# A change to a kernel

A Trainium2 kernel in raw Bass. Each change is traced through the code before it is run; then its result is given, and at the end why.

## The inputs

From the reference program:

~~~python
D_MODEL = 1024
BATCH = 1
SEQ = 512
DEPTH = 1
DEC_BATCH = 8
DEC_SEQ = 1
PAST_LEN = 4096
PAGE_SIZE = 128
MLSTM_HEADS = 4
MLSTM_WIDTH = D_MODEL
MLSTM_HEAD_DIM = MLSTM_WIDTH // MLSTM_HEADS
CHUNK = 128
S5_WIDTH = D_MODEL // 2
S5_GROUP = 16
S5_GROUPS = S5_WIDTH // S5_GROUP
S5_STATE = 64
D_FF = -(-(8 * D_MODEL) // (3 * 256)) * 256
P_TOTAL = 4 * MLSTM_WIDTH + 2 * MLSTM_HEADS + S5_WIDTH + 2 * D_MODEL
EPS = 1e-6
kernel_name = "mlstm_s5_gated_hybrid_step"
~~~

The reference program's inputs, by name, type and shape:

~~~text
x_prompt: float32 [1, 512, 1024]
x_sample: float32 [8, 1, 1024]
state_mlstm_C: float32 [1, 8, 4, 256, 256]
state_mlstm_n: float32 [1, 8, 4, 256]
state_mlstm_m: float32 [1, 8, 4]
state_s5_re: float32 [1, 8, 32, 64]
state_s5_im: float32 [1, 8, 32, 64]
norm_mix_g: float32 [1, 1024]
w_in: float32 [1, 1024, 6664]
b_in: float32 [1, 6664]
mlstm_norm_g: float32 [1, 1024]
w_a: float32 [1, 1024, 1024]
s5_A_re: float32 [1, 32, 64]
s5_A_im: float32 [1, 32, 64]
s5_log_dt: float32 [1, 32]
s5_B_re: float32 [1, 32, 64, 16]
s5_B_im: float32 [1, 32, 64, 16]
s5_C_re: float32 [1, 32, 16, 64]
s5_C_im: float32 [1, 32, 16, 64]
s5_D: float32 [1, 512]
w_glu: float32 [1, 512, 512]
b_glu: float32 [1, 512]
w_b: float32 [1, 512, 1024]
w_out: float32 [1, 1024, 1024]
norm_ffn_g: float32 [1, 1024]
w_ff1: float32 [1, 1024, 2816]
w_ff3: float32 [1, 1024, 2816]
w_ff2: float32 [1, 2816, 1024]
norm_final_g: float32 [1024]
~~~

## The kernel

This version passes the check below. Parts that the changes do not touch are left out, as marked.

~~~python
from contextlib import ExitStack
import concourse.bass as bass
from concourse import mybir
F32 = mybir.dt.float32
F32R = mybir.dt.float32r
ALU = mybir.AluOpType
ACT = mybir.ActivationFunctionType
P = 128
D = 1024
KC = D // P
SEQ, NS = 512, 8
T = SEQ + NS
HALVES = ((0, 256), (256, 264))
H, DH = 4, 256
NE = DH // P
SC = SEQ // P
F_TILES = 22
L = 8
NB = SEQ // L
LEVELS = 6
PAIRS = 4
NCOL = 1 + NB + NS
# ... lines 23 to 55 left out
    def plus(self, k):
        return At(self.static + k, self.coef, self.i)
# ... lines 58 to 81 left out
    def add(self, ins):
        ins.then_inc(self.sem, 1)
        self.n += 1
    def settle(self):
        self.eng.wait_ge(self.sem, self.n if self.i is None else self.coef * self.i + self.n)
    def do(self, ins):
        self.add(ins)
        self.settle()
def build(nc, wst, xt, small, apar, vbias, c0, y_o, cp_o, mp_o, s5p_o, cs_o, ns_o, ms_o, s5s_o):
    v_scr = nc.dram_tensor("v_scratch", (NS, DH), F32, kind="Internal").ap()
# ... lines 92 to 94 left out
    with ctx:
        def sem(name):
            return ctx.enter_context(nc.semaphore(name))
        cursor = [-(-nc.sbuf_base // 64) * 64]
        def sb(name, shape, dt=F32, at=None, pad=0):
            n = 4
            for d in shape[1:]:
                n *= d
            if at is not None:
                assert at + n <= nc.sbuf_usable_end
                return nc.alloc_sbuf_tensor_at(name, shape, dt, offset=at)
            t = nc.alloc_sbuf_tensor_at(name, shape, dt, offset=cursor[0])
            cursor[0] += -(-(n + pad) // 64) * 64
            return t
# ... lines 109 to 120 left out
        HH = sb("h_high", [P, KC, T], F32R)
        HL = sb("h_low", [P, KC, T], F32R)
        YS = sb("s5_out", [P, 4, T])
        at_small = cursor[0]
# ... lines 125 to 129 left out
        BPs = sb("bbar_p", [P, 2, P // 4 * PAIRS])
        Kb = sb("conv_kernels", [P, L, P])
        at_ba = cursor[0]
        BA = sb("b_abar", [P, 2, L, P])
        CA = sb("c_abar", [P, 2, L + 1, P])
        assert cursor[0] - at_ba >= 2 * 4 * 4 * T
        S = sb("s5_state", [P, 2, PAIRS, NCOL])
        S1 = sb("s5_tmp1", [P, 2, PAIRS, NB])
        S2 = sb("s5_tmp2", [P, 2, PAIRS, NB])
        pt = [sb(f"pool_tmp{k}", [P, 4 * P]) for k in range(2)]
        vS = sb("v_samples", [P, DH], pad=1536)
        s5p = sb("s5_prompt_out", [P, 2, 16])
        at_wt = cursor[0]
        Wt = sb("attn_weights", [P, SC, SEQ])
        KS = sb("k_scaled", [P, SC, DH])
        V = sb("V", [P, SC, DH + 1], pad=256)
        assert cursor[0] - at_wt >= 4 * KC * T
        at_kt = cursor[0]
        kT = sb("kT", [P, NE, T])
        qT = sb("qT", [P, NE, T])
        vb = sb("v_bias", [P, DH])
        at_os = cursor[0]
        oS = sb("o_gate", [P, NE, T])
        HO = sb("head_h", [P, NE, T])
        emt = sb("exp_minus_m", [P, SEQ])
        CO = sb("c_prompt_out", [P, NE, DH + 1])
        spl = sb("sample_small", [P, 5, NE * NS])
        st = sb("s5_sample_tmp", [P, 2, 2 * PAIRS * NS])
        wk4 = sb("wk_columns", [P, SC])
        m_out = sb("m_out", [H, 1 + NS])
        a_tile = sb("abar_tile", [P, 2, 3, 64 + PAIRS])
# ... lines 161 to 171 stand in the diff
            return sm[:, SM[name][0]:SM[name][1]]
        def par_of(h, name):
            return hp[:, h, HP[name][0]:HP[name][1]]
        def hpv(name):
            return hp[:, :, HP[name][0]:HP[name][1]]
        ident = smv("ident")
        s0 = smv("s0").rearrange("p (c g b) -> p c g b", c=2, b=NS)
# ... lines 179 to 183 left out
        xsq = [sb(f"x_sq{k}", [P, T], at=at_wt + 2112 * k) for k in range(2)]
        xg = [sb(f"x_scaled{k}", [P, T], at=at_wt + 2112 * (2 + k)) for k in range(2)]
        rx = sb("x_rstd", [P, T], at=at_wt + 2112 * 4)
# ... lines 187 to 190 left out
        sel = sb("sel_rows", [H, H, P], at=at_wt + 10560)
        r24 = sb("sample_gates", [H, 24], at=at_wt + 10560 + 2048)
        av = sb("a_row", [H, SEQ], at=at_wt + 10560 + 2048 + 128)
        HAf = sb("heads_out", [P, KC, T], at=at_wt)
        X1 = sb("x_residual", [P, KC, T], at=at_wt)
# ... lines 196 to 202 left out
        at_late = cursor[0] = at_kt + 4 * 4 * T
# ... lines 204 to 206 left out
        assert cursor[0] <= nc.sbuf_usable_end, ("late", cursor[0])
# ... lines 208 to 224 left out
        Q = ctx.enter_context(nc.psum_tensor("Q", [P, 4, 512], F32))
        A, B = 0, 2
# ... lines 227 to 237 left out
        pow_ready, f_ready, bbar_ready = sem("pow_ready"), sem("f_ready"), sem("bbar_ready")
        dve_own, act_own, pool_own = sem("dve_own"), sem("act_own"), sem("pool_own")
        u_ready, k0_ready, k1_ready, q0_ready, q1_ready = (sem(n) for n in ("u_ready", "k0_ready", "k1_ready", "q0_ready", "q1_ready"))
        built_ba, baq_act, baq_pool, uq_ready = sem("built_ba"), sem("baq_act"), sem("baq_pool"), sem("uq_ready")
        built = sem("built")
        conv_done, conv_used = sem("conv_done"), sem("conv_used")
        x_done = sem("x_done")
        x_used = sem("x_used")
        scanned = sem("scanned")
        mb_out, mb_first, mb_in, exp_ready, w_ready = (sem(n) for n in ("mb_out", "mb_first", "mb_in", "exp_ready", "w_ready"))
        vb_in, v_ready = sem("vb_in"), sem("v_ready")
        scores_done, s_ready = sem("scores_done"), sem("s_ready")
        o0_ready, o1_ready = sem("o0_ready"), sem("o1_ready")
        num_done, den_abs, h_ready, qn_ready = sem("num_done"), sem("den_abs"), sem("h_ready"), sem("qn_ready")
        kt_done, ks_ready, c_done, co_ready = sem("kt_done"), sem("ks_ready"), sem("c_done"), sem("co_ready")
        y_done, y_raw, ys_ready = sem("y_done"), sem("y_raw"), sem("ys_ready")
        c_in, vs_out, vb_spread, c_scaled, c_new = sem("c_in"), sem("vs_out"), sem("vb_spread"), sem("c_scaled"), sem("c_new")
# ... lines 255 to 259 left out
        small_out, ha_in, x1_in = sem("small_out"), sem("ha_in"), sem("x1_in")
# ... lines 261 to 284 left out
        def _(act):
# ... lines 286 to 290 left out
            def after(n):
                act.wait_ge(unit_done, n.val(1, 1))
                high(n.plus(RING))
# ... lines 294 to 314 left out
            act.activation(rx[:, 0:256], G[:, B, 0:256], ACT.Sqrt, bias=eps[:, 0:1], scale=1.0 / D).then_inc(rx_root, 1)
            act.activation(rx[:, 256:T], G[:, B + 1, 0:264], ACT.Sqrt, bias=eps[:, 0:1], scale=1.0 / D).then_inc(rx_root, 1)
            for k in range(KC):
                act.wait_ge(xg_ready, k + 1)
                copy(HH[:, k, :], xg[k % 2][:]).then_inc(hh_ready, 1)
            after(At(0))
# ... lines 321 to 324 left out
            after(At(N_MIX))
            after(At(N_MIX + 1))
            after(At(N_MIX + 2))
# ... lines 328 to 330 left out
            after(At(N_MIX + 3))
            act.wait_ge(mb_out, 16)
            act.dma_start(MB[:].rearrange("p c t -> p (c t)"), mb_scr[0].rearrange("c t -> (c t)").partition_broadcast(P)).then_inc(mb_first, 16)
            after(At(N_MIX + 4))
            def glu(m):
                if m % 2 == 1:
                    after(At(N_GLU + m // 2))
                else:
                    act.wait_ge(glu_sig, m // 2 + 1)
                pair = A if m % 2 == 0 else B
# ... lines 341 to 343 left out
            def gelu(h):
                act.wait_ge(y_raw, h + 1)
                act.activation(YS[:, h, :], YS[:, h, :], ACT.Gelu_apprx_tanh).then_inc(ys_ready, 1)
            def body(h):
                n = At(N_MIX + PER_HEAD * h)
                act.wait_ge(built_ba, h + 1)
# ... lines 350 to 356 stand in the diff
                last.then_inc(baq_act, 1)
                if h == 0:
                    act.wait_ge(gates_ready, 1)
                    act.wait_ge(mb_first, 16)
                else:
                    act.wait_ge(ha_ready, h)
                    act.wait_ge(mb_in, 16 * h)
                act.activation(emt[:], MB[:, 1, :], ACT.Exp, scale=-1.0)
                for j in range(SC):
                    last = act.activation(Wt[:, j, P * j:SEQ], MB[:, 0, P * j:SEQ], ACT.Exp,
                                          bias=par_of(h, "acol")[:, j:j + 1], scale=-1.0)
# ... lines 368 to 373 stand in the diff
                act.activation(oS[:, 0, 0:256], G[:, B, 0:256], ACT.Sigmoid, bias=par_of(h, "bias")[:, 5:6])
                act.activation(oS[:, 0, 256:T], G[:, B + 1, 0:264], ACT.Sigmoid, bias=par_of(h, "bias")[:, 5:6]).then_inc(o0_ready, 1)
                high(n.plus(7 + RING))
                act.wait_ge(c_in, 16 * h + 16)
# ... lines 378 to 385 stand in the diff
                    last = copy(KS[:, j, :], G[:, B + j // 2, 256 * (j % 2):256 * (j % 2) + 256], scale=wk4[:, j:j + 1])
                last.then_inc(ks_ready, 1)
                act.wait_ge(unit_done, n.val(1, 9))
                act.activation(oS[:, 1, 0:256], G[:, A, 0:256], ACT.Sigmoid, bias=par_of(h, "bias")[:, 6:7])
                act.activation(oS[:, 1, 256:T], G[:, A + 1, 0:264], ACT.Sigmoid, bias=par_of(h, "bias")[:, 6:7]).then_inc(o1_ready, 1)
                high(n.plus(8 + RING))
                act.wait_ge(conv_done, h + 1)
                for jj in range(PAIRS):
                    r = slice(32 * jj, 32 * jj + 32)
                    last = copy(Kb[r, :, r], Q[r, 3, 0:256].rearrange("p (d c) -> p d c", d=L))
                last.then_inc(conv_used, 1)
                act.wait_ge(x_done, h + 1)
                for c in range(2):
                    last = copy(S[:, c, :, 1:NCOL].rearrange("p (b j) n -> p b j n", b=2),
                                G[:, B:B + 2, 0:288].rearrange("p b (j c n) -> p b j c n", j=2, c=2)[:, :, :, c, :])
                last.then_inc(x_used, 1)
                act.wait_ge(c_done, h + 1)
                if h >= 1:
                    act.wait_ge(co_out, 16 * h)
                for d in range(NE):
                    last = copy(CO[:, d, :], G[:, A + d, 0:DH + 1])
# ... lines 407 to 425 stand in the diff
            act.wait_ge(ys_ready, H)
            act.wait_ge(y_done, H)
            for m in range(4):
                copy(YH[:, m, :], YS[:, m, :]).then_inc(yh_ready, 1)
            glu(0)
# ... lines 431 to 439 left out
            for m, n in steps(act, KC, PER_MERGE, 3, N_MERGE, peel=1):
                act.wait_ge(curb, m.val(1, 1))
                for g, (t, ready) in enumerate(((t1, gate1_ready), (t2, gate2_ready))):
                    act.wait_ge(unit_done, n.val(1, 2 * g + 1))
                    act.wait_ge(ml_ready, m.val(1, 1))
                    act.activation(t[:, 0:256], G[:, A, 0:256], ACT.Sigmoid, bias=cur_b[:, g:g + 1])
                    act.activation(t[:, 256:T], G[:, A + 1, 0:264], ACT.Sigmoid, bias=cur_b[:, g:g + 1]).then_inc(ready, 1)
                    high(n.plus(2 * g + RING))
                    after(n.plus(2 * g + 1))
# ... lines 449 to 455 left out
            for m, n in steps(act, KC, 1, 3, N_OUT):
                after(n)
# ... lines 458 to 461 left out
                copy(HH[:, bass.ds(m.val(), 1), :], xs[0][:].unsqueeze(1)).then_inc(xfh_ready, 1)
            act.wait_ge(fsq_summed, 1)
            act.activation(fr[:, 0:256], Q[:, 2, 0:256], ACT.Sqrt, bias=eps[:, 0:1], scale=1.0 / D)
            act.activation(fr[:, 256:T], Q[:, 3, 0:264], ACT.Sqrt, bias=eps[:, 0:1], scale=1.0 / D).then_inc(fr_root, 1)
            for f, n in steps(act, F_TILES, 2, 3, N_FF):
                after(n)
                act.wait_ge(ffa_ready, f.val(1, 2))
                act.activation(ff_a[0][:], ff_a[0][:], ACT.Silu).then_inc(ffa_silu, 1)
                after(n.plus(1))
                act.wait_ge(hid_raw, f.val(1, 1))
                copy(HIDH[:, bass.ds(f.val(), 1), :], ff_b[0][:].unsqueeze(1)).then_inc(hidh_ready, 1)
            for m, n in steps(act, KC, 3, 2, N_DOWN, loops=3):
                for j in range(3):
                    if m.i is not None or m.static < KC - 1:
                        after(n.plus(j))
# ... lines 477 to 481 left out
            act.activation(fr[:, 256:T], Q[:, 3, 0:264], ACT.Sqrt, bias=eps[:, 0:1], scale=1.0 / D).then_inc(fin_root, 1)
# ... lines 483 to 487 left out
        def _(pool):
# ... lines 489 to 492 left out
            def add(o, a, b):
                own.do(tt(o, a, b, ALU.add))
# ... lines 495 to 500 left out
            pool.memset(S[:, :, :, 0:1], 0.0).then_inc(s5_params, 1)
# ... lines 502 to 540 left out
            def build_ba(i):
# ... lines 542 to 544 left out
                for lev, w in enumerate((1, 2, 4)):
# ... lines 546 to 559 left out
                    else:
                        tt(o_im, f0, f1, ALU.add).then_inc(built_ba, 1)
            def build_ca(i):
                csrc = [CR.rearrange("p (t n) -> p t n", t=4), CN[:].rearrange("p (t n) -> p t n", t=4)]
                for c in range(2):
                    own.do(pool.tensor_copy(CA[:, c, 0:1, :], csrc[c][:, bass.ds(i, 1), :]))
                for lev, a, o, w in ((0, 0, 1, 1), (1, 0, 2, 2), (2, 0, 4, 4), (2, 4, 8, 1)):
                    def c3(ap):
                        return ap.rearrange("p k (g c) -> p k g c", c=32)
                    a_re, a_im = (a_tile[:, c, lev, 64:64 + PAIRS].unsqueeze(1).unsqueeze(3).broadcast_to([P, w, PAIRS, 32]) for c in range(2))
                    b_re, b_in = c3(CA[:, 0, a:a + w, :]), c3(CA[:, 1, a:a + w, :])
                    o_re, o_in = c3(CA[:, 0, o:o + w, :]), c3(CA[:, 1, o:o + w, :])
                    f0 = p0[:, 0:w * P].rearrange("p (k g c) -> p k g c", k=w, c=32)
                    f1 = p1[:, 0:w * P].rearrange("p (k g c) -> p k g c", k=w, c=32)
                    mul(f0, b_re, a_re)
                    mul(f1, b_in, a_im)
                    add(o_re, f0, f1)
                    mul(f0, b_in, a_re)
                    mul(f1, b_re, a_im)
                    sub(o_in, f0, f1)
            def build_bp(i):
                bsrc = [BR[:, 512:1024].rearrange("p (t n) -> p t n", t=4), BI[:, 512:1024].rearrange("p (t n) -> p t n", t=4)]
                own.do(pool.tensor_copy(BPs[:, 0:1, :], bsrc[0][:, bass.ds(i, 1), :]))
                pool.tensor_copy(BPs[:, 1:2, :], bsrc[1][:, bass.ds(i, 1), :]).then_inc(built, 1)
            def spread_uq(h):
                pool.wait_ge(u_ready, h + 1)
                ut = YS[:, h, 0:SEQ].rearrange("p (h q b) -> p h q b", h=2, q=4)
                for jj in range(PAIRS):
                    r = slice(32 * jj, 32 * jj + 32)
                    for q in range(4):
                        own.do(pool.tensor_copy(UQ[32 * q:32 * q + 32, jj, :, 0:NB], ut[r, :, q, :]))
                    last = pool.tensor_copy(UQ[96:128, jj, 1, NB:NB + NS], YS[r, h, SEQ:T])
                    if jj < PAIRS - 1:
                        own.do(last)
                last.then_inc(uq_ready, 1)
                pool.wait_ge(uq_ready, h + 1)
            def spread_half(h):
                for q in (2, 3):
                    for jj in range(PAIRS):
                        last = pool.tensor_copy(BAQ[32 * q:32 * q + 32, jj, :, :, :], BA[32 * jj:32 * jj + 32, :, 3 - q:L:4, :])
                        if q == 2 or jj < PAIRS - 1:
                            own.do(last)
                last.then_inc(baq_pool, 1)
                pool.wait_ge(baq_pool, h + 1)
            guards = [0]
            def guard(s, value):
                g = guards[0] = guards[0] + 1
                pool.wait_ge(s, value)
                return tt(junk_p[:, g:g + 1], junk_p[:, 0:1], junk_p[:, 0:1], ALU.mult)
            def load_vb(h):
                pool.dma_start(vb[:], vbias[h:h + 1].rearrange("a n -> (a n)").partition_broadcast(P)).then_inc(vb_in, 16)
            def load_cs(h):
                pool.dma_start(CS[:].rearrange("p a b c -> p (a b c)"), c0[h:h + 1].rearrange("a p n -> (a p) n")).then_inc(c_in, 16)
            def body(h):
                guard(exp_ready, h + 1)
                for j in range(SC):
                    dg = Wt[:, j, P * j:P * j + P]
# ... lines 617 to 647 stand in the diff
                if h < H - 1:
                    guard(cs_out, 16 * h + 16)
                    load_cs(h + 1)
                guard(ha_ready, h + 1)
                pool.dma_start(ha_scr[:, 2 * h:2 * h + 2, :], HO[:]).then_inc(ha_out, 16)
            p0, p1 = pt[0][:], pt[1][:]
            load_vb(0)
# ... lines 655 to 667 stand in the diff
            pool.dma_start(HAf[:], ha_scr).then_inc(ha_in, 16)
            pool.dma_start(mp_o, m_out[:, 0:1]).then_inc(small_out, 16)
            pool.dma_start(ms_o, m_out[:, 1:1 + NS]).then_inc(small_out, 16)
            pool.dma_start(s5p_o, s5p[:]).then_inc(small_out, 16)
            pool.dma_start(s5s_o, s0).then_inc(small_out, 16)
            pool.dma_start(ns_o, n0).then_inc(small_out, 16)
            guard(co_out, 16 * H)
            guard(cs_out, 16 * H).then_inc(stores_done, 1)
            pool.wait_ge(small_out, 80)
            pool.wait_ge(hal_ready, KC)
            pool.dma_start(X1[:], xt).then_inc(x1_in, 16)
        @block.vector
        def _(dve):
            own = Order(dve, dve_own)
            tt, ts, stt = dve.tensor_tensor, dve.tensor_scalar, dve.scalar_tensor_tensor
# ... lines 683 to 741 left out
            def h_low(k):
                dve.wait_ge(hh_ready, k + 1)
                tt(HL[:, k, :], xg[k % 2][:], HH[:, k, :].bitcast(F32), ALU.subtract).then_inc(hl_ready, 1)
            for k in range(KC):
                if k >= 2:
                    dve.wait_ge(hl_ready, k - 1)
                stt(xg[k % 2][:], X[:, k, :], g_mix[:, k:k + 1], rx[:], ALU.mult, ALU.mult).then_inc(xg_ready, 1)
# ... lines 749 to 764 left out
            stt(ab[:], fg[:], -1.0, fg[:], ALU.mult, ALU.max).then_inc(rows_in, 1)
# ... lines 766 to 768 left out
            def take_u(h):
# ... lines 770 to 775 left out
                ts(YS[:, h, SEQ:T], G[:, B + 1, 256:264], par_of(h, "bias")[:, 0:1], None, ALU.add).then_inc(u_ready, 1)
                low(n.plus(RING))
            def k_or_q(h, j):
                n = At(N_MIX + PER_HEAD * h)
                dst, e, pair, ready = ((kT, 0, A, k0_ready), (kT, 1, B, k1_ready), (qT, 0, A, q0_ready), (qT, 1, B, q1_ready))[j]
                done(n.plus(1 + j))
                bias = par_of(h, "bias")[:, 1 + j:2 + j]
                for half, (c, w) in enumerate(HALVES):
                    args = (bias, DH ** -0.5, ALU.add, ALU.mult) if dst is kT else (bias, None, ALU.add)
                    last = ts(dst[:, e, c:c + w], G[:, pair + half, 0:w], *args)
                    if half == 0:
                        own.add(last)
                last.then_inc(ready, 1)
                low(n.plus(1 + j + RING))
# ... lines 790 to 801 left out
            own.do(tt(m_out[:, 1:1 + NS], r24[:, 0:8], ig[:, SEQ:T], ALU.max))
            own.add(tt(r24[:, 8:16], ig[:, SEQ:T], m_out[:, 1:1 + NS], ALU.subtract))
            own.add(ts(r24[:, 16:24], m_out[:, 1:1 + NS], -1.0, None, ALU.mult))
            own.do(tt(r24[:, 0:8], r24[:, 0:8], m_out[:, 1:1 + NS], ALU.subtract))
            own.do(dve.tensor_copy(sel[:], bcast(ident[0:H, 0:H], 2, [H, H, P])))
            credit(r24_raw)
            k_or_q(0, 1)
# ... lines 809 to 819 left out
            dve.memset(UQ[:], 0.0).then_inc(bbar_ready, 1)
            k_or_q(0, 2)
            def put(name_re, name_im, level, re, im):
                a, b = HP[name_re][0] + PAIRS * level, HP[name_im][0] + 2 * PAIRS * level
                v = lambda ap: ap.rearrange("p (t j) -> p t j", t=4)
                own.add(dve.tensor_copy(hp[:, :, a:a + PAIRS], v(re)))
                own.add(ts(hp[:, :, b:b + PAIRS], v(im), -1.0, None, ALU.mult))
                own.add(dve.tensor_copy(hp[:, :, b + PAIRS:b + 2 * PAIRS], v(im)))
# ... lines 828 to 839 left out
            own.add(dve.tensor_copy(hpv("acol").rearrange("p h j -> p j h"), Q[:, 0, 0:SC * H].rearrange("p (j h) -> p j h", h=H)))
            own.do(dve.tensor_copy(hpv("samp"), Q[:, 1, 0:24 * H].rearrange("p (h n) -> p h n", n=24)))
            dve.memset(V[:, :, DH:DH + 1], 1.0).then_inc(gates_ready, 1)
            dve.wait_ge(gates_ready, 1)
            k_or_q(0, 3)
            def body(h):
# ... lines 846 to 851 stand in the diff
                done(n.plus(6))
                for half in range(2):
                    own.add(tt(V[:, 2 * half:2 * half + 2, 0:DH], G[:, A + half, :].rearrange("p (j e) -> p j e", j=2),
                               bcast(vb[:], 1, [P, 2, DH]), ALU.add))
                tt(vS[:], G[:, B, 0:DH], vb[:], ALU.add).then_inc(v_ready, 1)
                low(n.plus(5 + RING))
                low(n.plus(6 + RING))
                dve.wait_ge(w_ready, h + 1)
                own.do(dve.tensor_copy(wk4[:], Wt[:, :, SEQ - 1]))
                dve.wait_ge(scores_done, h + 1)
                for j in range(SC):
                    w = SEQ - P * j
                    q_bank, q_off = (j, 0) if j < 2 else (2, 256 * (j - 2))
                    last = tt(Wt[:, j, P * j:SEQ], Q[:, q_bank, q_off:q_off + w], Wt[:, j, P * j:SEQ], ALU.mult)
                    if j < SC - 1:
                        own.add(last)
                last.then_inc(s_ready, 1)
                own.add(tt(kw, kT[:, :, SEQ:T], bcast(samp[:, 8:16], 1, [P, NE, NS]), ALU.mult))
                n_i = n0[:, h, :, :]
# ... lines 871 to 885 stand in the diff
                own.add(tt(HO[:, 0, 0:SEQ], Q[:, 1, :], emt[:], ALU.mult))
# ... lines 887 to 892 stand in the diff
                u1, u2 = (st[:, x, :].rearrange("p (c j b) -> p c j b", c=2, b=NS) for x in range(2))
                own.add(tt(u1, s_i, par_of(h, "one_re").unsqueeze(1).unsqueeze(3).broadcast_to([P, 2, PAIRS, NS]), ALU.mult))
                im2 = par_of(h, "one_im").rearrange("p (c j) -> p c j", c=2)
                for c in range(2):
                    own.add(tt(u2[:, c], s0[:, 1 - c, g4, :], bcast(im2[:, c], 2, [P, PAIRS, NS]), ALU.mult))
                own.settle()
                own.do(tt(u1, u1, u2, ALU.add))
                own.do(tt(S[:, :, :, 1 + NB:NCOL], S[:, :, :, 1 + NB:NCOL], u1, ALU.add))
                dve.tensor_copy(s_i, S[:, :, :, 1 + NB:NCOL]).then_inc(s5s_ready, 1)
                def doubling(lev):
                    sh = 1 << lev
                    m = NB - sh
                    re = par_of(h, "scan_re")[:, PAIRS * lev:PAIRS * lev + PAIRS].unsqueeze(1).unsqueeze(3).broadcast_to([P, 2, PAIRS, m])
                    im = par_of(h, "scan_im")[:, 2 * PAIRS * lev:2 * PAIRS * (lev + 1)].rearrange("p (c j) -> p c j", c=2).unsqueeze(3).broadcast_to([P, 2, PAIRS, m])
                    src, dst = S[:, :, :, 1:1 + m], S[:, :, :, 1 + sh:1 + NB]
                    a, b = S1[:, :, :, 0:m], S2[:, :, :, 0:m]
                    own.add(tt(a, src, re, ALU.mult))
                    own.do(tt(b, S[:, ::-1, :, 1:1 + m], im, ALU.mult))
                    own.do(tt(a, a, b, ALU.add))
                    own.do(tt(dst, dst, a, ALU.add))
                more = h < H - 1
# ... lines 914 to 935 stand in the diff
                own.settle()
                own.do(stt(rc[:, 0, :], de[:, 0, :], -1.0, de[:, 0, :], ALU.mult, ALU.max))
                own.do(tt(rc[:, 0, :], rc[:, 0, :], samp[:, 16:24], ALU.max))
# ... lines 939 to 950 stand in the diff
                    own.add(stt(HO[:, e, :], HO[:, e, :], par_of(h, "norm_g")[:, e:e + 1], rs, ALU.mult, ALU.mult))
# ... lines 952 to 957 stand in the diff
            for h in range(H):
                body(h)
            dve.wait_ge(yh_ready, 4)
            for m in range(4):
                tt(YL[:, m, :], YS[:, m, :], YH[:, m, :].bitcast(F32), ALU.subtract).then_inc(yl_ready, 1)
            done(At(N_GLU))
            low(At(N_GLU + RING))
            for m in range(4):
# ... lines 966 to 969 left out
                tt(sg[:, m, :], sg[:, m, :], YS[:, m, :], ALU.mult).then_inc(y2_ready, 1)
# ... lines 971 to 978 left out
            for m, n in steps(dve, KC, PER_MERGE, 3, N_MERGE, peel=1):
# ... lines 980 to 983 left out
                for g, (t, sig, used) in enumerate(((t1, gate1_ready, pair1_used), (t2, gate2_ready, pair2_used))):
# ... lines 985 to 990 left out
                    tt(t[:, 0:256], t[:, 0:256], G[:, B, 0:256], ALU.mult).then_inc(mrg, 1)
                    tt(t[:, 256:T], t[:, 256:T], G[:, B + 1, 0:264], ALU.mult).then_inc(used, 1)
# ... lines 993 to 1010 left out
            for m, n in steps(dve, KC, 1, 3, N_OUT):
# ... lines 1012 to 1028 left out
                tt(HL[:, mm, :], xs[0][:].unsqueeze(1), HH[:, mm, :].bitcast(F32), ALU.subtract).then_inc(xfl_ready, 1)
# ... lines 1030 to 1035 left out
            for f, n in steps(dve, F_TILES, 2, 3, N_FF):
# ... lines 1037 to 1039 left out
                tt(ff_a[0][:, 256:T], G[:, A + 1, 0:264], fr[:, 256:T], ALU.mult).then_inc(ffa_ready, 1)
                low(n.plus(RING))
                done(n.plus(1))
                tt(ff_b[0][:, 0:256], G[:, B, 0:256], fr[:, 0:256], ALU.mult).then_inc(ffb_half, 1)
                tt(ff_b[0][:, 256:T], G[:, B + 1, 0:264], fr[:, 256:T], ALU.mult).then_inc(ffb_ready, 1)
# ... lines 1045 to 1070 left out
            for m in range(KC):
                stt(X1[:, m, :], X1[:, m, :], g_fin[:, m:m + 1], fr[:], ALU.mult, ALU.mult).then_inc(y_ready, 1)
        @block.tensor
        def _(pe):
# ... lines 1075 to 1089 left out
            def unit(n, hi, lo, pair, cols=range(KC), **kw):
                pe.wait_ge(w_lo, n.val(1, 1))
                last = product(n.slot(), hi, lo, tiles(pair), cols, **kw)
                last.then_inc(unit_done, 1)
            pe.wait_ge(sq_added, KC)
            mm(G[:, B, 0:256], ones[:], xacc[:, 0:256], start=True, stop=True)
            mm(G[:, B + 1, 0:264], ones[:], xacc[:, 256:T], start=True, stop=True).then_inc(sq_summed, 1)
            unit(At(0), HH, HL, A, ready=hl_ready)
            unit(At(N_MIX), HH, HL, B)
            pe.wait_ge(rows_in, 1)
            unit(At(N_MIX + 1), HH, HL, A)
            pe.wait_ge(u_ready, 1)
            unit(At(N_MIX + 2), HH, HL, B)
            pe.wait_ge(k0_ready, 1)
            unit(At(N_MIX + 3), HH, HL, A)
            pe.wait_ge(r24_raw, 1)
            for j in range(SC):
                pe.transpose(Q[:, 0, H * j:H * j + H], av[:, P * j:P * j + P], ident[0:H, 0:H])
            pe.wait_ge(r24_ready, 1)
            for h in range(H):
                last = mm(Q[:, 1, 24 * h:24 * h + 24], sel[:, h, :], r24[:], start=True, stop=True)
            last.then_inc(cols_done, 1)
            pe.wait_ge(k1_ready, 1)
            unit(At(N_MIX + 4), HH, HL, B)
            def glu(m):
# ... lines 1115 to 1117 left out
                if m == 0:
                    pe.wait_ge(co_ready, H)
# ... lines 1120 to 1123 left out
                product(n.slot(), YH, YL, tiles(A if m % 2 == 0 else B), range(4), w0=4 * (m % 2)).then_inc(
                    glu_sig if m % 2 == 0 else unit_done, 1)
            def v_tile(n, tile):
                cols = slice(P * tile, P * tile + P) if tile < 4 else slice(T - P, T)
                out = G[:, A + tile // 2, 256 * (tile % 2):256 * (tile % 2) + 256] if tile < 4 else G[:, B, 0:256]
                for k in range(KC):
                    sl = n.plus(5 + k // 4).slot()
                    wc = slice(256 * (k % 4), 256 * (k % 4) + 256)
                    for t, (w, h) in enumerate(((WH, HH), (WH, HL), (WL, HH))):
                        last = mm(out, h[:, k, cols], w[sl][:, wc], start=k == 0 and t == 0, stop=k == KC - 1 and t == 2)
                return last
            def y_conv(h):
                pe.wait_ge(scanned, h + 1)
                for d in range(L):
                    mm(Q[:, 3, NB * d:SEQ], Kb[:, d, :], YS[:, h, 0:NB * (L - d)], start=d == 0, stop=False, skip_group_check=True)
                for t in range(L):
                    for c in range(2):
                        for jj in range(PAIRS):
                            last = mm(Q[32 * jj:32 * jj + 32, 3, NB * t:NB * t + NB], CA[:, c, t + 1, 32 * jj:32 * jj + 32],
                                      S[:, c, jj, 0:NB], start=False, stop=t == L - 1 and c == 1, skip_group_check=True)
                last.then_inc(y_done, 1)
            def body(h):
                n = At(N_MIX + PER_HEAD * h)
# ... lines 1147 to 1152 stand in the diff
                last.then_inc(unit_done, 2)
                pe.wait_ge(k1_ready, h + 1)
                if h == 0:
                    pe.wait_ge(gates_ready, 1)
                else:
                    pe.wait_ge(rms_root, h)
                for j in range(SC):
                    q_bank, q_off = (j, 0) if j < 2 else (2, 256 * (j - 2))
                    for e in range(NE):
# ... lines 1162 to 1169 stand in the diff
                for j in range(SC):
                    mm(Q[:, 0, P * j:SEQ], ones[:], Wt[:, j, P * j:SEQ], start=j == 0, stop=j == SC - 1)
                for e in range(NE):
                    for j in range(SC):
                        last = mm(Q[:, 1 + e, P * j:SEQ], V[:, j, P * e:P * e + P], Wt[:, j, P * j:SEQ],
                                  start=j == 0, stop=j == SC - 1)
                last.then_inc(num_done, 1)
                pe.wait_ge(o0_ready, h + 1)
                for j in range(SC):
                    for e in range(NE):
                        last = pe.transpose(G[:, B + j // 2, 256 * (j % 2) + P * e:256 * (j % 2) + P * e + P],
                                            kT[:, e, P * j:P * j + P], ident)
                last.then_inc(kt_done, 1)
                unit(n.plus(8), HH, HL, A)
                pe.wait_ge(built, h + 1)
                if h >= 1:
                    pe.wait_ge(y_raw, h)
                for jj in range(PAIRS):
                    for c in range(2):
                        last = mm(Q[32 * jj:32 * jj + 32, 3, 0:256], BPs[:, c, 32 * jj:32 * jj + 32],
# ... lines 1190 to 1195 left out
                for jj in range(PAIRS):
                    for c in range(2):
                        bank, at = B + jj // 2, 144 * (jj % 2) + 72 * c
                        mm(G[:, bank, at:at + NB + NS], BAQ[:, jj, c, 0, :], UQ[:, jj, 1, :], start=True, stop=False)
                        last = mm(G[:, bank, at:at + NB], BAQ[:, jj, c, 1, :], UQ[:, jj, 0, 0:NB], start=False, stop=True)
                last.then_inc(x_done, 1)
                pe.wait_ge(o1_ready, h + 1)
                for d in range(NE):
                    for j in range(SC):
                        last = mm(G[:, A + d, 0:DH + 1], KS[:, j, P * d:P * d + P], V[:, j, :], start=j == 0, stop=j == SC - 1)
                last.then_inc(c_done, 1)
                more = h < H - 1
# ... lines 1208 to 1217 stand in the diff
                    for j in range(4):
                        for d in range(NE):
                            last = mm(Q[32 * j:32 * j + 32, 2, 256 * g:256 * g + 256], qT[:, d, T - 32:T], CS[:, 4 * g + j, d, :],
# ... lines 1221 to 1228 stand in the diff
                for g in range(2):
                    for e in range(NE):
                        mm(Q[:, 0, 8 * e + 4 * g:8 * e + 4 * g + 4], emt[:, 256 * g + P * e:256 * g + P * e + P],
                           ident[:, 24 + 4 * g:24 + 4 * g + 100:33], start=True, stop=True)
                for e in range(NE):
                    mm(Q[:, 0, 16:24], ones[:], spl[:, 2, NS * e:NS * e + NS], start=e == 0, stop=e == NE - 1)
                for jj in range(PAIRS):
                    for c in range(2):
                        last = mm(Q[32 * jj:32 * jj + 32, 0, 24:32], CA[:, c, 0, 32 * jj:32 * jj + 32], S[:, c, jj, 1 + NB:NCOL],
# ... lines 1238 to 1251 stand in the diff
            glu(0)
            glu(1)
            glu(2)
            glu(3)
            for m, n in steps(pe, KC, PER_MERGE, 3, N_MERGE):
                pe.wait_ge(gate2_ready, m.val(1, 1))
                unit(n, HH, HL, A)
                pe.wait_ge(pair2_used, m.val(1, 1))
                pe.wait_ge(yl_ready, 8)
                unit(n.plus(1), Y2H, Y2L, B, cols=range(4))
                pe.wait_ge(gate1_ready, m.val(1, 1))
                unit(n.plus(2), HH, HL, A)
                pe.wait_ge(pair1_used, m.val(1, 1))
                pe.wait_ge(hal_ready, KC)
                unit(n.plus(3), HAH, HAL, B)
            pe.wait_ge(pair2_used, KC + 1)
            for m, n in steps(pe, KC, 1, 3, N_OUT, peel=2):
                if m.i is None and m.static == 0:
                    unit(n, MH, ML, 0, ready=ml_ready, past=1)
                else:
                    pe.wait_ge(x1_ready, m.val(1, 1))
                    unit(n, MH, ML, 2 * (m.static % 3))
            for f, n in steps(pe, F_TILES, 2, 3, N_FF, peel=1):
                if f.i is None and f.static == 0:
                    pe.wait_ge(x1_ready, KC + 3)
                    unit(n, HH, HL, A, ready=xfl_ready, past=1)
                    pe.wait_ge(fsq_added, KC + 1)
                    mm(Q[:, 2, 0:256], ones[:], facc[:, 0:256], start=True, stop=True)
                    mm(Q[:, 3, 0:264], ones[:], facc[:, 256:T], start=True, stop=True).then_inc(fsq_summed, 1)
                else:
                    pe.wait_ge(ffa_ready, f.val(1, 1))
                    unit(n, HH, HL, A)
                pe.wait_ge(ffb_ready, f.val(1, 1))
                unit(n.plus(1), HH, HL, B)
            pe.wait_ge(ffa_ready, F_TILES + 1)
            for m, n in steps(pe, KC, 3, 2, N_DOWN, loops=3, peel=2):
                if m.static != 0:
                    pe.wait_ge(x2_ready, m.val(1, 1))
                for j in range(3):
                    if m.static == 0:
                        pe.wait_ge(hidl_ready, DOWN_CUT[j + 1] + 1)
                    unit(n.plus(j), HIDH, HIDL, A if m.static % 2 == 0 else B, cols=range(DOWN_CUT[j], DOWN_CUT[j + 1]),
                         start=j == 0, stop=j == 2)
            pe.wait_ge(x2_added, KC + 1)
            mm(Q[:, 2, 0:256], ones[:], facc[:, 0:256], start=True, stop=True)
            mm(Q[:, 3, 0:264], ones[:], facc[:, 256:T], start=True, stop=True).then_inc(fsq_summed, 1)
# ... lines 1298 to 1412 left out
~~~

## The check

Each version is built for the chip and then run in the instruction-level simulator with its race detector on. The run must end, and the outputs must be finite and agree with the reference within bounds. A version can fail by a data race, a semaphore race, a deadlock, NaN or inf, wrong values, a read of memory that it has not written, or a refusal by the build. The simulator fills memory that was never written with NaN and refuses most reads of bytes that still belong to an earlier tile.

## Change 1, to the kernel above

~~~diff
--- before.py
+++ after.py
@@ -161,11 +161,12 @@
         at_cs = cursor[0]
         CS = sb("c_samples", [P, NS, NE, DH])
         at_vb = cursor[0]
-        BAQ = sb("b_abar_by_step", [P, PAIRS, 2, 2, P], at=cursor[0])
-        vB = sb("v_spread", [P, NS, DH])
+        BAQ = sb("b_abar_by_step", [P, PAIRS, 2, 2, P])
         UQ = sb("u_by_step", [P, PAIRS, 2, NB + NS])
         assert cursor[0] <= nc.sbuf_usable_end, (cursor[0], nc.sbuf_usable_end)
         Wf = Wt[:].rearrange("p a b -> p (a b)")
+        vB = sb("v_spread", [P, NS, DH], at=at_wt)
+        den_mag = S1[:].rearrange("p a b c -> p (a b c)")
         HQ = Wf[:, 0:NE * T].rearrange("p (e t) -> p e t", e=NE)
         rs = Wf[:, NE * T:(NE + 1) * T]
         def smv(name):
@@ -350,7 +351,7 @@
                 if h == 0:
                     act.wait_ge(bbar_ready, 1)
                 else:
-                    act.wait_ge(c_new, h)
+                    act.wait_ge(x_done, h)
                 for q in (0, 1):
                     for jj in range(PAIRS):
                         last = copy(BAQ[32 * q:32 * q + 32, jj, :, :, :], BA[32 * jj:32 * jj + 32, :, 3 - q:L:4, :])
@@ -368,6 +369,8 @@
                 last.then_inc(exp_ready, 1)
                 after(n.plus(5))
                 after(n.plus(6))
+                act.wait_ge(v_ready, h + 1)
+                act.dma_start(v_scr, vS[P - NS:P, :]).then_inc(vs_out, 16)
                 if h >= 1:
                     gelu(h - 1)
                 act.wait_ge(unit_done, n.val(1, 8))
@@ -378,8 +381,12 @@
                 for b in range(NS):
                     last = copy(CS[:, b, :, :], CS[:, b, :, :], scale=par_of(h, "samp")[:, b:b + 1])
                 last.then_inc(c_scaled, 1)
+                act.wait_ge(vs_out, 16 * h + 16)
                 act.wait_ge(num_done, h + 1)
-                act.activation(Wf[:, 0:SEQ], Q[:, 0, :], ACT.Abs).then_inc(den_abs, 1)
+                if h >= 1:
+                    act.wait_ge(scanned, h)
+                act.activation(den_mag, Q[:, 0, :], ACT.Abs).then_inc(den_abs, 1)
+                act.dma_start(vB[:].rearrange("p b e -> p (b e)"), v_scr.rearrange("b e -> (b e)").partition_broadcast(P)).then_inc(vb_spread, 16)
                 act.wait_ge(kt_done, h + 1)
                 act.wait_ge(s_ready, h + 1)
                 for j in range(SC):
@@ -407,19 +414,20 @@
                 last.then_inc(co_ready, 1)
                 if h < H - 1:
                     after(n.plus(9))
-                    after(n.plus(10))
-                    after(n.plus(11))
                 act.wait_ge(smp_done, h + 1)
                 copy(emt[:], Q[:, 2, :]).then_inc(r_ready, 1)
                 if h < H - 1:
-                    after(n.plus(12))
+                    after(n.plus(10))
                 act.wait_ge(hs_ready, h + 1)
                 act.activation(HQ, HO[:], ACT.Square).then_inc(hq_ready, 1)
                 if h < H - 1:
-                    after(n.plus(13))
+                    after(n.plus(11))
+                    after(n.plus(12))
                 act.wait_ge(rms_done, h + 1)
                 act.activation(rs[:, 0:SEQ], Q[:, 0, :], ACT.Sqrt, bias=eps[:, 0:1], scale=1.0 / DH)
                 act.activation(rs[:, SEQ:T], Q[:, 2, 0:NS], ACT.Sqrt, bias=eps[:, 0:1], scale=1.0 / DH).then_inc(rms_root, 1)
+                if h < H - 1:
+                    after(n.plus(13))
             for h in range(H):
                 body(h)
             gelu(H - 1)
@@ -617,31 +625,32 @@
                     last = pool.affine_select(out=dg, in_=dg, compare_op=ALU.is_ge, fill=0.0, base=0,
                                               pattern=[[1, P]], channel_multiplier=-1)
                 last.then_inc(w_ready, 1)
+                pool.wait_ge(w_ready, h + 1)
                 if h < H - 1:
                     pool.dma_start(MB[:].rearrange("p c t -> p (c t)"), mb_scr[h + 1].rearrange("c t -> (c t)").partition_broadcast(P)).then_inc(mb_in, 16)
-                guard(v_ready, h + 1)
-                pool.dma_start(v_scr, vS[P - NS:P, :]).then_inc(vs_out, 16)
+                if h == 0:
+                    load_cs(0)
+                    pool.wait_ge(bbar_ready, 1)
+                    spread_half(0)
+                    spread_uq(0)
+                else:
+                    pool.wait_ge(y_done, h)
+                build_ca(h)
+                build_bp(h)
                 if h < H - 1:
+                    guard(v_ready, h + 1)
                     load_vb(h + 1)
-                if h >= 1:
-                    pool.wait_ge(y_done, h)
-                    build_ca(h)
-                    build_bp(h)
-                if h < H - 1:
                     pool.wait_ge(baq_act, h + 1)
                     pool.wait_ge(baq_pool, h + 1)
                     take_powers(h + 1)
                     build_ba(h + 1)
-                guard(vs_out, 16 * h + 16)
-                guard(x_done, h + 1)
-                pool.dma_start(vB[:].rearrange("p b e -> p (b e)"), v_scr.rearrange("b e -> (b e)").partition_broadcast(P)).then_inc(vb_spread, 16)
+                if h < H - 1:
+                    pool.wait_ge(built_ba, h + 2)
+                    pool.wait_ge(x_done, h + 1)
+                    spread_half(h + 1)
+                    spread_uq(h + 1)
                 guard(co_ready, h + 1)
                 pool.dma_start(cp_o[h:h + 1].rearrange("a p n -> (a p) n"), CO[:].rearrange("p a b -> p (a b)")).then_inc(co_out, 16)
-                if h < H - 1:
-                    spread_uq(h + 1)
-                    pool.wait_ge(built_ba, h + 2)
-                    pool.wait_ge(c_new, h + 1)
-                    spread_half(h + 1)
                 guard(c_new, h + 1)
                 guard(smp_done, h + 1)
                 pool.dma_start(cs_o[h:h + 1].rearrange("a p n -> (a p) n"), CS[:].rearrange("p a b c -> p (a b c)")).then_inc(cs_out, 16)
@@ -655,13 +664,7 @@
             take_powers(0)
             build_ba(0)
             pool.wait_ge(built_ba, 1)
-            pool.wait_ge(bbar_ready, 1)
-            spread_half(0)
-            spread_uq(0)
-            build_ca(0)
-            build_bp(0)
             pool.wait_ge(gates_ready, 1)
-            load_cs(0)
             for h in range(H):
                 body(h)
             guard(ha_out, 16 * H)
@@ -846,6 +849,11 @@
                 n = At(N_MIX + PER_HEAD * h)
                 samp = par_of(h, "samp")
                 kw, t8, qn, de, rc = (spl[:, x, :].rearrange("p (d b) -> p d b", d=NE) for x in range(5))
+                def take_y(g):
+                    dve.wait_ge(y_done, g + 1)
+                    stt(YS[:, g, 0:SEQ], YS[:, g, 0:SEQ], par_of(g, "skip"), Q[:, 3, :], ALU.mult, ALU.add).then_inc(y_raw, 1)
+                if h >= 1:
+                    take_y(h - 1)
                 dve.wait_ge(vb_in, 16 * h + 16)
                 if h >= 1:
                     dve.wait_ge(vs_out, 16 * h)
@@ -871,15 +879,10 @@
                 own.do(tt(t8, n_i, bcast(samp[:, 0:8], 1, [P, NE, NS]), ALU.mult))
                 own.do(tt(n_i, t8, kw, ALU.add))
                 tt(qn, n_i, qT[:, :, SEQ:T], ALU.mult).then_inc(qn_ready, 1)
-                def take_y(g):
-                    dve.wait_ge(y_done, g + 1)
-                    stt(YS[:, g, 0:SEQ], YS[:, g, 0:SEQ], par_of(g, "skip"), Q[:, 3, :], ALU.mult, ALU.add).then_inc(y_raw, 1)
-                if h >= 1:
-                    take_y(h - 1)
                 done(n.plus(7))
                 low(n.plus(7 + RING))
                 dve.wait_ge(den_abs, h + 1)
-                own.do(tt(emt[:], emt[:], Wf[:, 0:SEQ], ALU.max))
+                own.do(tt(emt[:], emt[:], den_mag, ALU.max))
                 own.do(dve.reciprocal(emt[:], emt[:]))
                 if h >= 1:
                     dve.wait_ge(ha_out, 16 * h)
@@ -887,6 +890,14 @@
                 tt(HO[:, 1, 0:SEQ], Q[:, 2, :], emt[:], ALU.mult).then_inc(h_ready, 1)
                 done(n.plus(8))
                 low(n.plus(8 + RING))
+                dve.wait_ge(vb_spread, 16 * h + 16)
+                dve.wait_ge(c_scaled, h + 1)
+                for b in range(NS):
+                    for d in range(NE):
+                        last = stt(CS[:, b, d, :], vB[:, b, :], kw[:, d, b:b + 1], CS[:, b, d, :], ALU.mult, ALU.add)
+                        if b < NS - 1 or d < NE - 1:
+                            own.add(last)
+                last.then_inc(c_new, 1)
                 dve.wait_ge(x_used, h + 1)
                 g4 = slice(PAIRS * h, PAIRS * h + PAIRS)
                 s_i = s0[:, :, g4, :]
@@ -914,22 +925,9 @@
                 doubling(0)
                 if more:
                     take_u(h + 1)
-                dve.wait_ge(vb_spread, 16 * h + 16)
-                dve.wait_ge(c_scaled, h + 1)
-                for b in range(NS):
-                    for d in range(NE):
-                        last = stt(CS[:, b, d, :], vB[:, b, :], kw[:, d, b:b + 1], CS[:, b, d, :], ALU.mult, ALU.add)
-                        if b < NS - 1 or d < NE - 1:
-                            own.add(last)
-                last.then_inc(c_new, 1)
+                doubling(1)
                 if more:
                     k_or_q(h + 1, 0)
-                doubling(1)
-                if more:
-                    k_or_q(h + 1, 1)
-                doubling(2)
-                if more:
-                    k_or_q(h + 1, 2)
                 dve.wait_ge(t_done, h + 1)
                 own.add(dve.tensor_copy(de[:, 0, :], Q[:, 0, 16:24]))
                 own.add(stt(YS[:, h, SEQ:T], YS[:, h, SEQ:T], par_of(h, "skip"), Q[:, 0, 24:32], ALU.mult, ALU.add))
@@ -939,12 +937,13 @@
                 own.do(dve.reciprocal(rc[:, 0, :], rc[:, 0, :]))
                 tt(HO[:, :, SEQ:T], Q[:, 0, 0:16].rearrange("p (e b) -> p e b", e=NE), bcast(rc[:, 0, :], 1, [P, NE, NS]),
                    ALU.mult).then_inc(hs_ready, 1)
+                doubling(2)
+                if more:
+                    k_or_q(h + 1, 1)
                 doubling(3)
                 if more:
-                    k_or_q(h + 1, 3)
+                    k_or_q(h + 1, 2)
                 doubling(4)
-                doubling(5)
-                dve.tensor_copy(s5p[:, :, g4], S[:, :, :, NB]).then_inc(scanned, 1)
                 dve.wait_ge(rms_root, h + 1)
                 own.do(dve.reciprocal(rs, rs))
                 for e in range(NE):
@@ -952,6 +951,10 @@
                 own.settle()
                 dve.wait_ge(o1_ready, h + 1)
                 tt(HO[:], HO[:], oS[:], ALU.mult).then_inc(ha_ready, 1)
+                if more:
+                    k_or_q(h + 1, 3)
+                doubling(5)
+                dve.tensor_copy(s5p[:, :, g4], S[:, :, :, NB]).then_inc(scanned, 1)
                 if not more:
                     take_y(h)
             dve.wait_ge(s5_params, 1)
@@ -1147,6 +1150,8 @@
                 pe.wait_ge(w_lo, n.val(1, 7))
                 pe.wait_ge(q0_ready, h + 1)
                 for tile in range(5):
+                    if tile == 3 and h >= 1:
+                        y_conv(h - 1)
                     if tile == 4:
                         pe.wait_ge(q1_ready, h + 1)
                     last = v_tile(n, tile)
@@ -1162,8 +1167,6 @@
                         last = mm(Q[:, q_bank, q_off:q_off + SEQ - P * j], kT[:, e, P * j:P * j + P], qT[:, e, P * j:SEQ],
                                   start=e == 0, stop=e == NE - 1)
                 last.then_inc(scores_done, 1)
-                if h >= 1:
-                    y_conv(h - 1)
                 pe.wait_ge(v_ready, h + 1)
                 unit(n.plus(7), HH, HL, B)
                 pe.wait_ge(s_ready, h + 1)
@@ -1208,10 +1211,6 @@
                 if more:
                     pe.wait_ge(x_used, h + 1)
                     unit(n.plus(9), HH, HL, B)
-                    pe.wait_ge(co_ready, h + 1)
-                    unit(n.plus(10), HH, HL, A)
-                    pe.wait_ge(u_ready, h + 2)
-                    unit(n.plus(11), HH, HL, B)
                 pe.wait_ge(c_new, h + 1)
                 pe.wait_ge(h_ready, h + 1)
                 for g in range(2):
@@ -1221,8 +1220,8 @@
                                       start=d == 0, stop=d == NE - 1)
                 last.then_inc(smp_done, 1)
                 if more:
-                    pe.wait_ge(k0_ready, h + 2)
-                    unit(n.plus(12), HH, HL, A)
+                    pe.wait_ge(co_ready, h + 1)
+                    unit(n.plus(10), HH, HL, A)
                 pe.wait_ge(r_ready, h + 1)
                 pe.wait_ge(qn_ready, h + 1)
                 pe.wait_ge(s5s_ready, h + 1)
@@ -1238,14 +1237,20 @@
                                   start=c == 0, stop=c == 1)
                 last.then_inc(t_done, 1)
                 if more:
-                    pe.wait_ge(k1_ready, h + 2)
-                    unit(n.plus(13), HH, HL, B)
+                    pe.wait_ge(u_ready, h + 2)
+                    unit(n.plus(11), HH, HL, B)
+                if more:
+                    pe.wait_ge(k0_ready, h + 2)
+                    unit(n.plus(12), HH, HL, A)
                 pe.wait_ge(hq_ready, h + 1)
                 for e in range(NE):
                     mm(Q[:, 0, :], ones[:], HQ[:, e, 0:SEQ], start=e == 0, stop=e == NE - 1)
                 for e in range(NE):
                     last = mm(Q[:, 2, 0:NS], ones[:], HQ[:, e, SEQ:T], start=e == 0, stop=e == NE - 1)
                 last.then_inc(rms_done, 1)
+                if more:
+                    pe.wait_ge(k1_ready, h + 2)
+                    unit(n.plus(13), HH, HL, B)
             for h in range(H):
                 body(h)
             y_conv(H - 1)
~~~

### Trace

1. Hunks in order.
- Allocation: BAQ takes the cursor itself, vB moves to `at=at_wt`, and `den_mag` views S1.
- ACT head start: waits `x_done` instead of `c_new`.
- ACT: gains the v_scr store and the vB load. Abs now writes den_mag behind `scanned`.
- ACT tail: `after(n+9..13)` is respaced.
- Pool body: store and vB load leave. `load_cs(0)`, `spread_half(0)`, `spread_uq(0)`, build_ca and build_bp enter. load_vb moves later, and the spreads move before the CO store.
- Pool prologue: those calls are removed.
- DVE: take_y moves to body start, the CS update moves before `x_used`, doublings and k_or_q are respaced, and `scanned` comes last.
- PE: y_conv(h-1) runs before v tile 3. Units 10 to 13 are spread around smp, t and rms.

2. Space. BAQ is 4·2·2·128·4 = 8192 B. vB is 8·256·4 = 8192 B. Formerly vB advanced the cursor and BAQ aliased it; now BAQ advances it by the same 8192, so the total is unchanged. Wt is 4·512·4 = 8192 B, so vB covers exactly Wt and touches neither KS nor V. S1 is 2·4·64 = 512 floats, exactly den_mag's [P, 512].

3. Does the vB load overwrite live Wt? ACT issues it after `num_done, h+1`. PE reached that after `s_ready`, which follows DVE's settled wk4 copy and the products in Wt. `w_ready` closes Pool's affine_select. ACT's own exps are closed by the chain exp_ready, w_ready, s_ready, num_done. Old rs and HQ of head h-1 are closed by `ha_ready, h`, awaited before the exps. All earlier accesses are ordered.

4. Does anything overwrite vB while DVE reads it? The next writer is the ACT Square into HQ (floats 0 to 1039), then rs (1040 to 1559). Before HQ, ACT waits `smp_done`, and PE waited `c_new, h+1` for that. c_new sits on the last of 16 stt instructions; the earlier 15 increment own, which is settled before `hs_ready`. HAf comes later still, behind ha_out.

5. v_scr. The store waits `v_ready`. The load waits `vs_out, 16*h + 16`, a full DMA count. The store of head h+1 must follow the load of head h: DVE awaits `vb_spread, 16*h + 16` before it can give v_ready h+2. vS reuse is held by `vs_out, 16*h` on DVE. Both DMAs are on ACT, but order comes from semaphores and not from the queue, which matches the Trainium skill's DMA page: two DMAs on one queue are unordered without the first's completion count.

6. den_mag against the scans. Head 0 has no earlier doubling. For h=1, ACT waits `scanned, 1`. It sits on the s5p copy after doubling(5), whose steps end in own.do, so S1 is idle. DVE then reads den_mag in an `own.do` before doubling(0) rewrites S1. Ordered both ways.

7. BAQ. With vB gone its only readers are PE's x products, so `act.wait_ge(x_done, h)` suffices. Pool's spread_half(h+1) waits `x_done, h + 1`, and so does spread_uq(h+1) for UQ. BA is rebuilt after baq_act and baq_pool h+1. PE's waits for uq_ready and baq are in lines left out, unchanged.

8. Can Pool's head 0 stall? It waits exp_ready 1. ACT needs built_ba 1 (prologue), bbar_ready, gates_ready and mb_first, none from the moved calls. Then load_cs(0), the spreads (u_ready 1 given), CA, BPs and `built` 1 follow. PE's wait on built comes after num_done; ACT's c_in 16 is reachable. No cycle.

9. Middle head h=1, y_conv(0). PE runs tiles 0 to 2 after q0_ready 2, then awaits scanned 1. DVE needs `done(unit 13)`, already issued by PE, then q1, doubling(5), scanned. DVE enters body(1) and take_y(0) waits y_done 1, which PE gives without needing DVE again. Tile 4 needs q1_ready 2, already given. Pool holds CA and BPs until y_done 1. Kb is rewritten only after conv_done 2, and S after x_done 2. Q bank 3 is next written after `y_raw, h`. Tile 3 opens a new group in bank A+1 after tile 2's has ended, while y_conv is in Q. No partial sum is cut.

10. Tail cycle, h=0. PE: unit 9 after x_used, smp after c_new, unit 10 after co_ready, t, unit 11 after u_ready 2, unit 12 after k0_ready 2, rms after hq, unit 13 after k1_ready 2. DVE: take_u (9), k0 (10), t_done, hs_ready, k1 (11), q0 (12), rms_root, ha_ready, q1 (13), scanned. ACT: after 9, smp_done, after 10, hs_ready, after 11 and 12, rms_done, rms_root, after 13. Each wait points to something earlier in the three lists. k1 precedes rms_root on DVE and unit 13 needs only k1, so it is free. Ring fills: high follows each `after` in the same unit order, and DVE's lows stay in order. RING is not printed. If it is 3, unit 13's low comes with unit 10, before it is needed.

11. G pairs: unit 9 in B is read by take_u, and unit 11 awaits u_ready. Unit 10 in A is read by k0, and unit 12 awaits k0_ready. Unit 11 in B is awaited through k1_ready by unit 13. Tiles 0 to 3 in A await q0_ready, tile 4 in B awaits q1_ready. No engine reads a bank being written.

12. Does c_new before x_used block? It needs vb_spread (ACT: vs_out, num_done, scanned h) and c_scaled (c_in). c_in h+1 comes from load_cs at the end of Pool's previous body, behind co_ready, c_new, smp_done and cs_out of that head. All precede. kw is settled by the following own.do before the stt loop reads it.

13. Q banks 0 and 2. Abs of Q0 precedes den_abs, then h_ready, then the smp write to bank 2 and later t in bank 0. The rms write to Q0 follows hq_ready, after DVE's t reads. The rms write to Q2 follows r_ready. Next scores await `rms_root, h`. Closed.

14. Last head. No units 9 to 13 run. DVE gives ha_ready, doubling(5), scanned 4, then take_y(3). PE's y_conv(3) awaits scanned 4, then y_done 4 frees take_y. Pool skips load_vb and the spreads but still builds CA and BPs for head 3. kT and qT rewrites for the next head follow units 10 to 13, issued after PE's last reads.

15. No fault emerged. The riskiest access is the ACT-issued vB load over Wt, closed by `act.wait_ge(num_done, h + 1)` before it and by PE's `c_new` wait before HQ. What remains is the ring depth and the unprinted setup aliases. The forecast is a pass.

Verdict before the run: it passes the check (chance of passing: 83 in 100).

### Result

The version failed with a data race.

~~~text
RaceCondition: Single-core race (core 0)
READ(s5_prompt_out_84) without proper synchronization with prior op WRITE(s5_prompt_out_84) which is DVE instruction #520, but this READ is only synchronized with DVE instructions through #515. The current op is SDMA packets on SWDGE queue 0 (qPoolDynamic) engines 0,1,2,3,4,5,6,7,8,9,10,11,12,13,14,15 (#26 on engine 0).
Prior Instruction I-2850 : DVE TensorCopy wait:S[dve_own]>=388 out=[dt.float32@s5_prompt_out_84_set+12:[[32, 128], [16, 2], [1, 4]]] in=[dt.float32@s5_state_78_set+64:[[584, 128], [73, 8]]]  update:S[scanned]++1
Current Instruction I-1967 :  PL DMACopy out=[dt.float32@out_s5p_set:[[32, 128], [1, 32]]] in=[dt.float32@s5_prompt_out_84_set:[[32, 128], [1, 32]]] queue=qPoolDynamic mode=Copy oob_is_err=True cce_op=AluOpType.bypass single_packet=False ant_dge_precooked=False  update:S[small_out]+=16
~~~

## Trying a fix

The store to `s5p_o` reads `s5p` while Pool is ordered only behind DVE #515; DVE #520 is the writer, the `tensor_copy` that increments `scanned`. The change moved `doubling(5)` and that copy below the `HO` product that gives `ha_ready`. `doubling(5)` holds four instructions, so `ha_ready` at #515 puts them at #516 to #519 and the copy at #520. Pool's last tie to DVE before the store is `guard(ha_ready, h + 1)`, which formerly covered the copy. With H = 4 the store must await `scanned` 4. A wait directly before it supplies that, keeps the later scan, and leaves the `HAf` load free. The neighbouring stores do not share the slip: the writes of `s0`, `n0` and `m_out` stay before the last `ha_ready`.

~~~diff
--- before.py
+++ after.py
@@ -672,4 +672,5 @@
             pool.dma_start(mp_o, m_out[:, 0:1]).then_inc(small_out, 16)
             pool.dma_start(ms_o, m_out[:, 1:1 + NS]).then_inc(small_out, 16)
+            pool.wait_ge(scanned, H)
             pool.dma_start(s5p_o, s5p[:]).then_inc(small_out, 16)
             pool.dma_start(s5s_o, s0).then_inc(small_out, 16)
~~~

`scanned` rises once per head on the copy itself, so value 4 covers every write of `s5p`. DVE reaches the fourth increment after `rms_root` and `o1_ready`, with no need of the late Pool stores, so no cycle arises. No space or DMA count changes. The remaining risk is a second hazard behind this one, in lines left out that also leaned on `ha_ready` following the scan; the printed users of S, S1 and Q bank 3 have their own waits. Chance of passing: 88 in 100.

The patched version passed the check.

The patched version passed, so the check found no second fault behind the race; it was not run on a chip. The patch cures the fault: the store now waits for the copy. It keeps the later scan, but the stores of `s0` and `n0`, which follow in Pool's order, now also stand behind `scanned` 4. Placing the wait and the `s5p` store after those two stores would free them; that was not run. The `X1` load would not be freed, since `pool.wait_ge(small_out, 80)` makes it wait for all five stores, the `s5p` store among them.

## Why change 1 failed

The deciding rule comes from the message: a DMA that reads what DVE wrote needs a wait that covers the write itself. Pool's `y_done` waits stop at 3, and so cover only the first three copies. Before the change, the fourth stood ahead of the `ha_ready` multiply on DVE, so the chain through `guard(ha_ready, h + 1)` covered it too.

On a chip. The Trainium skill's SBUF page says that DMA and engines use separate SBUF ports. A DVE instruction can delay the descriptor generation of a Pool-issued DMA, but such a delay does not make the DMA wait for the copy. A chip can therefore send out in `s5p_o` whatever bytes head 3's columns held before the copy. How often it would is not run.

The trace in hindsight. Step 14 is where the question was missed. It followed "DVE gives ha_ready, doubling(5), scanned 4, then take_y(3)" and PE's `y_conv(3)`, but never asked who else reads the `s5p` bytes written just before `scanned`. Step 10 also wrote down the new order, with q1 and `scanned` after `ha_ready`, and checked it only for a cycle and for the ring fills. Step 6 quoted the copy only to free S1.

The unstated assumption was that every consumer of the copy waits on `scanned`. The printed Pool tail shows otherwise: between `guard(ha_out, 16 * H)` and `pool.dma_start(s5p_o, s5p[:])` stand one load and two stores, with no wait. Tracing `ha_out` back to `ha_ready` would have ended at an instruction that the diff places before the copy.

Step 15's "No fault emerged" was therefore wrong, and so were its forecast of a pass and its list of what remained, which left out the `s5p` store. Step 10's clearance of the ring rested on an assumed RING of 3; the pass of the patched version shows no fault there, but does not print the depth.

To carry over. When a producer is moved behind a semaphore increment on its own engine, list every reader of its output and check that each is still ordered after the producer, through the producer's own increment or through one that is ordered after it. Include final stores, which may have relied on the old order through an unrelated semaphore.
